# A change to a kernel

A Trainium2 kernel in raw Bass. Each change is traced through the code before it is run; then its result is given, and at the end why.

## The inputs

From the reference program:

~~~python
D_MODEL = 1024
BATCH = 1
SEQ = 256
DEPTH = 2
N_HEADS = 16
HEAD_DIM = D_MODEL // N_HEADS
Q_BLOCK = 128
POOL_WINDOWS = (2, 4, 8, 16)
N_POOL_GROUPS = len(POOL_WINDOWS)
POOL_CH = D_MODEL // N_POOL_GROUPS
N_EXPERTS = 32
N_EXPERT_GROUPS = 4
EXPERTS_PER_GROUP = N_EXPERTS // N_EXPERT_GROUPS
TOPK_GROUPS = 1
TOP_K = 2
D_FF_EXPERT = D_MODEL // 2
EXPERT_BLOCK = 256
N_MIXERS = 2
N_ATTN = (DEPTH + 1) // 2
N_POOL = DEPTH // 2
RMS_EPS = 1e-6
N_EVEN = (DEPTH + 1) // 2
N_ODD = DEPTH // 2
M_WIDTH = D_MODEL // 2
M_HEADS = 4
M_HEAD_DIM = M_WIDTH // M_HEADS
M_CONV = 4
QKV_BLOCK = 4
M_CHUNK = 64
S_WIDTH = D_MODEL // 2
S_GROUP = 16
S_GROUPS = S_WIDTH // S_GROUP
S_STATE = 64
DT_MIN = 1e-3
DT_MAX = 1e-1
IN_EVEN = 2 * M_WIDTH + S_WIDTH
MIX_EVEN = M_WIDTH + S_WIDTH
H_EXPAND = 128
H_HEADS = D_MODEL // H_EXPAND
H_WIDTH = H_HEADS * H_EXPAND
H_CHUNK = 64
IN_ODD = 4 * H_WIDTH
D_FF = -(-8 * D_MODEL // (3 * 256)) * 256
EPS = 1e-6
_drawn_inputs = setup_inputs
def setup_inputs(seed=0):
    out = dict(first_inputs(seed))
    for name, value in second_inputs(seed + 1).items():
        if name != "x":
            out[name + "_2"] = value
    return out
def setup_inputs(seed=0):
    import zlib
    import numpy as np
    out = dict(_drawn_inputs(seed))
    spreads = {}
    factors = {'ab_conv_b_2': 4.808,
     'ab_a_re_2': 200.0,
     'ab_b_glu_2': 27.221,
     'c_lb_raw_2': 7.749,
     'ab_a_im_2': 31.6,
     'ab_log_dt_2': 34.472,
     'ab_b_re_2': 43.696,
     'ab_b_im_2': 43.944,
     'ab_c_re_2': 43.12,
     'ab_c_im_2': 44.504}
    for name, (base, spread) in spreads.items():
        noise = np.random.default_rng([zlib.crc32(name.encode()), seed]).standard_normal(out[name].shape)
        drawn = base * np.exp(spread * noise) if base else spread * noise
        out[name] = __import__('jax').numpy.asarray(drawn.astype(out[name].dtype))
    for name, factor in factors.items():
        out[name] = (out[name] * factor).astype(out[name].dtype)
    return out
~~~

## The kernel

This version passes the check below. Parts that the changes do not touch are left out, as marked.

~~~python
from contextlib import ExitStack
import numpy as np
import concourse.bass as bass
from concourse import mybir
ALU = mybir.AluOpType
ACT = mybir.ActivationFunctionType
F32 = mybir.dt.float32
I32 = mybir.dt.int32
U32 = mybir.dt.uint32
AX = mybir.AxisListType
P = 128
D = 1024
S = 256
TT = S // P
KD = D // P
# ... lines 16 to 94 left out
    def add(self, key, source, k, n, loads=1, slot=None):
# ... lines 96 to 114 left out
def build_program(nc, A, out):
    with ExitStack() as ctx:
# ... lines 117 to 124 left out
        hT = sb("hT", [P, KD, S])
# ... lines 126 to 131 left out
        ps = ctx.enter_context(nc.psum_tensor("ps", [P, 8, 512], F32))
# ... lines 133 to 181 left out
        def release(pe):
            pe.drain().then_inc(weights_used, 1)
# ... lines 184 to 191 left out
        def keep_busy(pe, count, bank):
            for _ in range(count):
                pe.matmul(ps[:, bank, 0:S], const("upto"), consts[:, 0:S], start=True, stop=True, skip_group_check=True)
# ... lines 195 to 360 left out
        def s5_tables(pool):
            v = chain["pool"]
            R = S_PAIRS
            half_tmp = hT.rearrange("p k s -> p (k s)").rearrange("p (q s) -> p q s", q=S_PAIRS)
# ... lines 365 to 400 left out
        def condition(pe, layer, third, pair, first, last):
# ... lines 402 to 409 left out
            release(pe)
# ... lines 411 to 462 left out
        class norm_steps:
# ... lines 464 to 473 left out
            def turned_to(self, k, t):
                on_dve = k in self.BY_DVE
                at = (self.BY_DVE if on_dve else self.BY_ACT).index(k) * P
                return hT[:, k, t * P:(t + 1) * P], ps[:, self.bank + 2 * t + on_dve, at:at + P]
# ... lines 478 to 558 left out
        def attention():
# ... lines 560 to 591 left out
            def proj_pe(pe):
                for c in range(4):
                    w = ring.take(pe, ("attn_in", c))
                    for j in range(4):
                        n = 4 * c + j
                        bank_free(pe, n)
                        for k in range(KD):
                            ins = pe.matmul(ps[:, n % BANKS, 0:S], w[:, k, j * P:(j + 1) * P], hT[:, k, :],
                                            start=(k == 0), stop=(k == KD - 1))
                        ins.then_inc(p_ready, 1)
                    release(pe)
# ... lines 603 to 605 left out
                for c in range(4, 6):
                    w = ring.take(pe, ("attn_in", c))
                    for t in range(TT):
                        n = 16 + 2 * (c - 4) + t
                        bank_free(pe, n)
                        for k in range(KD):
                            ins = pe.matmul(ps[:, n % BANKS, :], hT[:, k, t * P:(t + 1) * P], w[:, k, :],
                                            start=(k == 0), stop=(k == KD - 1))
                        ins.then_inc(p_ready, 1)
                    release(pe)
# ... lines 616 to 619 left out
                for t in range(TT):
                    for k in range(KD):
                        ins = pe.matmul(ps[:, 20 % BANKS, t * 16:(t + 1) * 16], hT[:, k, t * P:(t + 1) * P], w[:, k, :],
                                        start=(k == 0), stop=(k == KD - 1))
                ins.then_inc(p_ready, 1)
                release(pe)
# ... lines 626 to 726 left out
            def heads_pe(pe):
# ... lines 728 to 740 left out
                for t in range(TT):
                    for c, w in enumerate(units):
# ... lines 743 to 748 left out
                        if t == TT - 1:
                            release(pe)
# ... lines 751 to 819 left out
        def experts(layer, lead):
# ... lines 821 to 888 left out
            def route_pe(pe):
                pe.wait_ge(router_loaded, 32)
                wait_h(pe, turns)
                for r in range(2):
                    for g in range(4):
                        ins = pe.matmul(ps[32 * g:32 * g + 32, 0, 0:S], router[:, 4 * r + g, :], hT[:, 4 * r + g, :],
# ... lines 895 to 903 left out
                keep_busy(pe, 9 if layer else 2, 0)
# ... lines 905 to 1116 left out
            def quads_pe(pe):
                pe.drain().then_inc(combined, 1)
                keep_busy(pe, 5, 0)
# ... lines 1120 to 1271 left out
            def quads_dve(dve):
# ... lines 1273 to 1317 left out
                def take_y(b, to, banks, first_y=False):
                    if first_y:
                        dve.wait_ge(gates_taken, rows[0][0])
                    dve.wait_ge(y_ready, 2 * b + (2 * i0 + 1))
                    dve.tensor_tensor(to[:, 0:512], ps[:, banks[0], :], gates[:, 1, 0:512], ALU.mult).then_inc(y_taken, 1)
                    dve.wait_ge(y_ready, 2 * b + (2 * i0 + 2))
                    dve.tensor_tensor(to[:, 512:1024], ps[:, banks[1], :], gates[:, 1, 512:1024], ALU.mult).then_inc(y_taken, 1)
                def quad(i, b, overflow=False, first=False):
# ... lines 1326 to 1331 left out
                    take_y(b, y, (BU, BG), first)
                def wide_quad(b):
# ... lines 1334 to 1343 left out
                    take_y(b, y, (BU, BG))
                    take_y(b + 1, y_b, (BXB, BXA))
# ... lines 1346 to 1350 left out
            def all_pe(pe):
                lead_pe(pe)
                norm.pe_turn(pe, 0)
                keep_busy(pe, 6, norm.bank + 2)
                norm.pe_turn(pe, 1)
                keep_busy(pe, 3, 0)
# ... lines 1357 to 1404 left out
        def pooling():
# ... lines 1406 to 1408 left out
            def channel(k):
                return hT[:, k, :], ps[:, 4 + k // 2, (k % 2) * S:(k % 2 + 1) * S], scale_cols[:, k:k + 1]
            def pe_(pe):
                keep_busy(pe, 10, 4)
# ... lines 1413 to 1423 left out
                for t in range(TT):
                    for g in range(4):
                        pe.wait_ge(*((pooled_act, 2 * (g // 2) + 2) if g % 2 else (pooled_dve, 2 * (g // 2) + 2)))
                        for k in range(2):
                            ins = pe.matmul(ps[:, 2 * (g // 2) + t, (g % 2) * 256:(g % 2 + 1) * 256],
                                            hT[:, 2 * g + k, t * P:(t + 1) * P], pool_w[:, 2 * g + k, :],
# ... lines 1430 to 1456 left out
        def final_norm():
            last = norm_steps(turn=False, x_at=new_x(), scaled=False)
            norm = norm_steps(col("norm_g_2", 0, 8), x_at=new_x())
            def pe_(pe):
                keep_busy(pe, 16, norm.bank)
# ... lines 1462 to 1489 left out
        def residual_norm(ready, n, scale_cols):
# ... lines 1491 to 1503 left out
            def turned_to(k, t):
                o = (k % 2) * S + t * P
                return hT[:, k, t * P:(t + 1) * P], ps[:, 4 + k // 2, o:o + P]
# ... lines 1507 to 1550 left out
            def pe_tile(pe, t):
                if scale_cols is None:
                    return
                if t:
                    pe.wait_ge(h_first, 8 * (turns + 1))
                    keep_busy(pe, 14, 4)
# ... lines 1557 to 1569 left out
        def project_out(tag, fT, n, scale_cols):
            pe_tile, act_, dve_ = residual_norm(block_ready, n, scale_cols)
            def pe_(pe):
                units = [ring.take(pe, (tag, c)) for c in range(2)]
                for t in range(TT):
                    for c, w in enumerate(units):
# ... lines 1576 to 1579 left out
                        if t == TT - 1:
                            release(pe)
# ... lines 1582 to 1586 left out
        def feed_forward(layer, scale_cols):
# ... lines 1588 to 1604 left out
            def pe_(pe):
                f = 0
                for c, n in chunks:
                    a = ring.take(pe, ("w1", c))
                    b = ring.take(pe, ("w3", c))
                    for j in range(n // P):
                        if f >= 8:
                            pe.wait_ge(act_ready, f0 + f - 7)
                        for i, w in enumerate((a, b)):
                            for k in range(KD):
                                ins = pe.matmul(ps[:, f % 8, i * S:(i + 1) * S], w[:, k, j * P:(j + 1) * P], hT[:, k, :],
# ... lines 1616 to 1626 left out
                for r, n in rows[:-2]:
# ... lines 1628 to 1631 left out
                    release(pe)
                units = [(r, n, ring.take(pe, ("w2", r))) for r, n in rows[-2:]]
                for t in range(TT):
                    for r, n, w in units:
                        for k in range(n):
                            down(w, r, k, t)
                        if t == TT - 1:
                            release(pe)
# ... lines 1640 to 1655 left out
        def mixer_ab():
# ... lines 1657 to 1659 left out
            ring.add(("glu",), A["ab_w_glu_2"][0].rearrange("(k p) n -> p k n", p=P), 4, 512, slot=1)
# ... lines 1661 to 1682 left out
            mixT = hT
            W = 3 * P
            flat_h = hT.rearrange("p k s -> p (k s)")
# ... lines 1686 to 1692 left out
            (tile_ready, tile_taken, spread_ready, conv_ready, conv_done, forget_step, b_ready, aT_ready, mT_ready, qk_ready,
             ex_ready, w_ready, num_ready, den_ready, num_taken, shift_ready, hn_ready, hn_act, hnT_ready, skipped) = (
                sem("ab_" + n) for n in (
                    "tile_ready", "tile_taken", "spread_ready", "conv_ready", "conv_done", "forget_step", "b_ready",
# ... lines 1697 to 1702 left out
            US, XM, Z0, QKV, VT, GATES, Z = 0, 4, 8, 9, 21, 23, 23
            QK, LG, NUM, GLU, Y = (4, 0), (5, 1), (6, 2), (3, 7, 0, 1), 7
            def bank(n):
                return ps[:, 4 + n % 3, :] if n < Z + 1 else ps[:, 4 + (n - Z) % 2, :]
            def all_pe(pe):
                def open_tile(n):
                    if n >= Z + 1:
                        pe.wait_ge(tile_taken, n - 1)
                    elif n >= 3:
                        pe.wait_ge(tile_taken, n - 2)
                    return bank(n)
                def project(w, j, n, ks=range(KD)):
                    o = open_tile(n) if ks[0] == 0 else bank(n)
                    for k in ks:
                        ins = pe.matmul(o[:, 0:S], w[:, k, j * P:(j + 1) * P], hT[:, k, :], start=(k == 0), stop=(k == KD - 1))
                    if k == KD - 1:
                        ins.then_inc(tile_ready, 1)
                def states(c):
                    pe.wait_ge(tile_taken, US + c + 1)
                    if c:
                        pe.wait_ge(bu_taken, c)
                    for q in range(4):
                        rows = slice(32 * q, 32 * q + 32)
                        for n in range(2):
                            ins = pe.matmul(ps[:, q, n * S:(n + 1) * S], BT[rows, n, c, :], usT[rows, c, :], start=True, stop=True)
                    ins.then_inc(bu_ready, 1)
                def outputs(c):
                    pe.wait_ge(x_ready, c + 1)
                    if c:
                        pe.wait_ge(y_taken, c)
                    for i, (n, part) in enumerate(((0, z[:, 0]), (1, z[:, 1]), (1, t_re), (0, t_im))):
                        for q in range(4):
                            ins = pe.matmul(ps[32 * q:32 * q + 32, Y, 0:S], CT[:, n, c, 32 * q:32 * q + 32], part[:, q, :],
                                            start=(i == 0), stop=(i == 3))
                    ins.then_inc(y_ready, 1)
                def scores(h):
                    qk, lg = ps[:, QK[h % 2], :], ps[:, LG[h % 2], :]
                    if h == 1:
                        pe.wait_ge(bu_taken, 4)
                    if h >= 2:
                        pe.wait_ge(w_ready, h - 1)
                    q, k = qkvT[:, h, :], qkvT[:, 4 + h, :]
                    pe.matmul(qk[:, 0:S], k[:, 0:P], q, start=True, stop=True)
                    pe.matmul(qk[:, S:W], k[:, P:S], q[:, P:S], start=True, stop=True)
                    head = ident[:, h:h + 1].to_broadcast([P, P])
                    pe.matmul(lg[:, 0:S], head, m_rows, start=True, stop=False)
                    pe.matmul(lg[:, 0:P], ident, const("mask_st"), start=False, stop=True)
                    pe.matmul(lg[:, S:W], head, m_rows[:, P:S], start=True, stop=False)
                    pe.matmul(lg[:, S:W], ident, const("mask_st"), start=False, stop=True).then_inc(qk_ready, 1)
                def mix(h):
                    pe.wait_ge(w_ready, h + 1)
                    if h >= 2:
                        pe.wait_ge(num_taken, h - 1)
                    o, w = ps[:, NUM[h % 2], :], weight[:, h % 2, :]
                    n = M_DIM + 1
                    pe.matmul(o[:, 0:n], w[:, 0:P], v_ext[:, 0, h, :], start=True, stop=True)
                    pe.matmul(o[:, 256:256 + n], w[:, P:S], v_ext[:, 0, h, :], start=True, stop=False)
                    pe.matmul(o[:, 256:256 + n], w[:, S:W], v_ext[:, 1, h, :], start=False, stop=True).then_inc(num_ready, 1)
                def glu(n, w):
                    for k in range(4):
                        ins = pe.matmul(ps[:, GLU[n], 0:S], w[:, k, n * P:(n + 1) * P], yT[:, k, :], start=(k == 0), stop=(k == 3))
                    ins.then_inc(glu_ready, 1)
                w = ring.take(pe, ("ab_in", 2))
                project(w, 0, US)
                project(w, 1, US + 1, range(KD // 2))
                states(0)
                project(w, 1, US + 1, range(KD // 2, KD))
                project(w, 2, US + 2)
                project(w, 3, US + 3)
                release(pe)
                w = ring.take(pe, ("ab_in", 0))
                project(w, 0, XM)
                states(1)
                project(w, 1, XM + 1)
                outputs(0)
                project(w, 2, XM + 2)
                project(w, 3, XM + 3)
                release(pe)
                w = ring.take(pe, ("ab_in", 1))
                project(w, 0, Z0)
                pe.wait_ge(spread_ready, 1)
                pe.wait_ge(conv_done, 1)
                for n in range(12):
                    which, c = divmod(n, 4)
                    source = xcT[:, c, :] if which < 2 else xm[:, c, PAD:PAD + S]
                    o = open_tile(QKV + n)
                    pe.matmul(o[:, 0:S], spread[:, which, c, :], source, start=True, stop=True).then_inc(tile_ready, 1)
                states(2)
                for t in range(TT):
                    o = open_tile(VT + t)
                    for c in range(4):
                        ins = pe.matmul(o[:, c * P:(c + 1) * P], xm[:, c, PAD + t * P:PAD + (t + 1) * P],
                                        spread[:, 2, c, :], start=True, stop=True)
# ... lines 1796 to 1821 stand in the diff
                ins.then_inc(mT_ready, 1)
                pe.wait_ge(tile_taken, Z + 4)
                scores(0)
                pe.wait_ge(forget_step, FLOOR)
                keep_busy(pe, 4, 6)
                for h in range(4):
                    if h < 3:
                        scores(h + 1)
                    else:
                        pe.wait_ge(num_taken, 2)
                        keep_busy(pe, 9, NUM[1])
                    mix(h)
                outputs(3)
# ... lines 1835 to 1841 stand in the diff
                    pe.wait_ge(hn_act, h + 1)
                    for t in range(TT):
# ... lines 1844 to 1850 stand in the diff
                def take_tile(n, o, i, f=ACT.Identity, scale=1.0):
                    act.wait_ge(tile_ready, n + 1)
                    act.activation(o, i, f, scale=scale).then_inc(tile_taken, 1)
                load_gain(act, 0, A["norm_g_2"][0, 1])
                for j in range(4):
                    take_tile(US + j, usT[:, j, :], bank(US + j)[:, 0:S])
                for j in range(4):
                    take_tile(XM + j, xm[:, j, PAD:PAD + S], bank(XM + j)[:, 0:S])
                take_tile(Z0, szT[:, 0, :], bank(Z0)[:, 0:S], ACT.Silu)
                act.wait_ge(conv_ready, 1)
                act.activation(xcT, conv, ACT.Silu).then_inc(conv_done, 1)
                for n in range(12):
                    take_tile(QKV + n, qkvT[:, n, :], bank(QKV + n)[:, 0:S], scale=M_DIM ** -0.5 if 4 <= n < 8 else 1.0)
                for t in range(TT):
                    take_tile(VT + t, v_ext[:, t, :, 0:M_DIM], bank(VT + t).rearrange("p (h d) -> p h d", h=4))
                act.wait_ge(conv_done, 1)
                for h in range(4):
                    ins = act.activation(conv[:, h, :], xcT[:, h, :], ACT.Identity, scale=col("ab_skip_2", h))
                ins.then_inc(skipped, 1)
                take_tile(GATES, pre, bank(GATES)[:, 0:16].rearrange("p (t n) -> p t n", t=TT))
                act.wait_ge(forget_step, ABS)
                act.activation(t3, t2, ACT.Exp).then_inc(exp_ready, 1)
                act.wait_ge(exp_ready, 2)
                act.activation(t2, t3, ACT.Ln, bias=1.0).then_inc(ln_ready, 1)
                for j in range(1, 4):
                    take_tile(Z + j, szT[:, j, :], bank(Z + j)[:, 0:S], ACT.Silu)
                def normalized(h):
                    act.wait_ge(den_ready, h + 1)
                    o = ps[:, NUM[h % 2], :].rearrange("p (t n) -> p t n", t=TT)
                    for t in range(TT):
                        ins = act.activation(h_tok[:, t, h, :], o[:, t, 0:M_DIM], ACT.Identity, scale=den[:, h, t, 1:2])
                    ins.then_inc(num_taken, 1)
                for h in range(4):
                    act.wait_ge(qk_ready, h + 1)
                    if h >= 2:
                        act.wait_ge(w_ready, h - 1)
                    lg = ps[:, LG[h % 2], :]
                    act.activation(expd[:, h % 2, 0:S], lg[:, 0:S], ACT.Exp, bias=a_tok[:, 0, h:h + 1])
                    act.activation(expd[:, h % 2, S:W], lg[:, S:W], ACT.Exp, bias=a_tok[:, 1, h:h + 1]).then_inc(ex_ready, 1)
                    if h == 0:
                        act.wait_ge(forget_step, FLOOR)
                        act.activation(m_tok, t1, ACT.Exp, scale=-1.0).then_inc(exp_ready, 1)
                    if h:
                        normalized(h - 1)
                normalized(3)
                act.wait_ge(y_taken, 4)
                act.activation(yT, yT, ACT.Gelu_apprx_tanh).then_inc(g_done, 1)
                act.wait_ge(var_ready, 1)
                act.activation(sd, sd, ACT.Sqrt).then_inc(sd_ready, 1)
                act.wait_ge(shift_ready, 1)
                for h in range(4):
                    o = h_tok[:, 1, h, :]
                    act.activation(o, o, ACT.Identity, scale=rstd[:, 1, h:h + 1], bias=shift[:, h:h + 1]).then_inc(hn_act, 1)
                for n in range(4):
                    act.wait_ge(glu_ready, n + 1)
                    act.activation(mixT[:, 4 + n, :], ps[:, GLU[n], 0:S], ACT.Sigmoid, bias=col("ab_b_glu_2", n)).then_inc(sig_ready, 1)
            def all_dve(dve):
                v = chain["dve"]
                def rotation(c):
                    return cosT[:, 4 * c:4 * c + 4, :], sinT[:, 4 * c:4 * c + 4, :]
                def turn_in(c, i):
                    co, si = rotation(c)
                    re, im = ps[:, 0:4, 0:S], ps[:, 0:4, S:2 * S]
                    if i == 0:
                        dve.wait_ge(bu_ready, c + 1)
                        if c:
                            dve.wait_ge(y_ready, c)
                    o, part, r = ((z[:, 0], re, co), (z[:, 1], im, co), (t_re, im, si), (t_im, re, si))[i]
                    ins = dve.tensor_tensor(o, part, r, ALU.mult)
                    if i == 3:
                        ins.then_inc(bu_taken, 1)
                def turned_in(c):
                    dve.wait_ge(bu_taken, c + 1)
                    dve.tensor_tensor(z[:, 0], z[:, 0], t_re, ALU.add)
                    v(dve.tensor_tensor(z[:, 1], z[:, 1], t_im, ALU.subtract))
                def scans(c, pairs):
                    for q in pairs:
                        decay = pc[:, 0, 4 * c + q:4 * c + q + 1].to_broadcast([P, S])
                        dve.tensor_tensor_scan(t_re[:, q, :], decay, z[:, 0, q, :], 0.0, ALU.mult, ALU.add)
                        ins = dve.tensor_tensor_scan(t_im[:, q, :], decay, z[:, 1, q, :], 0.0, ALU.mult, ALU.add)
                    v(ins)
                def turn_out(c):
                    co, si = rotation(c)
                    dve.tensor_tensor(z[:, 0], t_re, co, ALU.mult)
                    v(dve.tensor_tensor(z[:, 1], t_im, co, ALU.mult))
                    dve.tensor_tensor(t_re, t_re, si, ALU.mult)
                    dve.scalar_tensor_tensor(out=t_im, in0=t_im, scalar=-1.0, in1=si, op0=ALU.mult, op1=ALU.mult).then_inc(x_ready, 1)
                def take_y(c):
                    dve.wait_ge(y_ready, c + 1)
                    dve.scalar_tensor_tensor(out=yT[:, c, :], in0=usT[:, c, :], scalar=col("ab_d_2", c),
                                             in1=ps[:, Y, 0:S], op0=ALU.mult, op1=ALU.add).then_inc(y_taken, 1)
# ... lines 1942 to 1953 left out
                def forget():
                    dve.wait_ge(tile_taken, GATES + 1)
# ... lines 1956 to 1965 left out
                    dve.tensor_tensor(a_tok, pre[:, :, 0:4], b_tok, ALU.subtract).then_inc(forget_step, 1)
                def running_max():
                    dve.wait_ge(aT_ready, 1)
                    v(dve.tensor_copy(a_rows[0:4, :], ps[0:4, 6, 0:S]))
                    v(dve.tensor_tensor_scan(m_rows[0:4, :], ones[0:4, 0:1].to_broadcast([4, S]), a_rows[0:4, :], 0.0,
                                             ALU.mult, ALU.max))
                    dve.tensor_scalar(m_rows[0:4, :], m_rows[0:4, :], -1.0, None, ALU.mult).then_inc(forget_step, 1)
                def floor():
                    dve.wait_ge(mT_ready, 1)
                    dve.tensor_tensor(t1, b_tok, ps[:, 6, 0:2 * P].rearrange("p (t h) -> p t h", t=TT)[:, :, 0:4],
                                      ALU.subtract).then_inc(forget_step, 1)
                def weigh(h):
                    dve.wait_ge(ex_ready, h + 1)
                    if h >= 2:
                        dve.wait_ge(num_ready, h - 1)
                    dve.tensor_tensor(weight[:, h % 2, :], expd[:, h % 2, :], ps[:, QK[h % 2], 0:W], ALU.mult).then_inc(w_ready, 1)
                def finish(h):
                    dve.wait_ge(num_ready, h + 1)
                    if h == 0:
                        dve.wait_ge(exp_ready, 3)
                    o = ps[:, NUM[h % 2], :].rearrange("p (t n) -> p t n", t=TT)
                    d, r = den[:, h, :, 0], den[:, h, :, 1]
                    v(dve.tensor_copy(r, o[:, :, M_DIM]))
                    v(dve.scalar_tensor_tensor(out=d, in0=r, scalar=-1.0, in1=r, op0=ALU.mult, op1=ALU.max))
                    v(dve.tensor_tensor(d, d, m_tok[:, :, h], ALU.max))
                    dve.reciprocal(r, d).then_inc(den_ready, 1)
                def statistics(h):
                    dve.wait_ge(num_taken, h + 1)
                    for t in range(TT):
                        ins = dve.bn_stats(stats[:, t, h, :], h_tok[:, t, h, :])
                    v(ins)
                    for t in range(TT):
                        ins = dve.bn_aggr(mean_var[:, t, h, :], stats[:, t, h, :])
                    v(ins)
                def variances():
                    dve.tensor_scalar(sd, mean_var[:, :, :, 1], EPS, None, ALU.add).then_inc(var_ready, 1)
                def normed():
                    dve.wait_ge(sd_ready, 1)
                    v(dve.reciprocal(rstd, sd))
                    dve.scalar_tensor_tensor(out=shift, in0=mean_var[:, 1, :, 0], scalar=-1.0, in1=rstd[:, 1, :],
                                             op0=ALU.mult, op1=ALU.mult).then_inc(shift_ready, 1)
                    for h in range(4):
                        dve.tensor_scalar(h_tok[:, 0, h, :], h_tok[:, 0, h, :], mean_var[:, 0, h, 0:1], rstd[:, 0, h:h + 1],
                                          ALU.subtract, ALU.mult).then_inc(hn_ready, 1)
                def mlstm_out():
                    dve.wait_ge(skipped, 1)
                    for h in range(4):
                        dve.wait_ge(hnT_ready, h // 2 + 1)
                        v(dve.scalar_tensor_tensor(out=conv[:, h, :], in0=ps[:, 4 + h // 2, (h % 2) * S:(h % 2 + 1) * S],
                                                   scalar=col("ab_mh_gain_2", h), in1=conv[:, h, :], op0=ALU.mult, op1=ALU.add))
                        dve.tensor_tensor(mixT[:, h, :], conv[:, h, :], szT[:, h, :], ALU.mult)
                def glu_out(n):
                    dve.wait_ge(sig_ready, n + 1)
                    dve.tensor_tensor(mixT[:, 4 + n, :], yT[:, n, :], mixT[:, 4 + n, :], ALU.mult)
                dve.memset(xm[:, :, 0:PAD], 0.0)
                dve.memset(m_rows, 0.0)
                v(dve.memset(v_ext[:, :, :, M_DIM:M_DIM + 1], 1.0))
                dve.wait_ge(ab_loads, 80)
                for n in range(3):
                    shape = [P, 4, 32, 4]
                    ins = dve.tensor_tensor(spread[:, n, :, :].rearrange("p c (n e) -> p c n e", e=4),
                                            const("quads").rearrange("p (a n) -> p a n", a=1).rearrange("p a (n e) -> p a n e", e=4).to_broadcast(shape),
                                            quad_w[:, n, :, :].unsqueeze(2).to_broadcast(shape), ALU.mult)
                ins.then_inc(spread_ready, 1)
                for i in range(4):
                    turn_in(0, i)
                turned_in(0)
                scans(0, range(4))
                turn_out(0)
                for n in range(2):
                    convolve(n)
                take_y(0)
                for i in range(4):
                    turn_in(1, i)
                for n in range(2, 4):
                    convolve(n)
                turned_in(1)
                scans(1, range(4))
                turn_out(1)
                take_y(1)
# ... lines 2046 to 2063 stand in the diff
                finish(0)
                scans(3, range(2, 4))
                weigh(2)
                finish(1)
                turn_out(3)
                weigh(3)
                finish(2)
                for h in range(2):
                    statistics(h)
                finish(3)
                take_y(3)
                for h in range(2, 4):
# ... lines 2076 to 2085 stand in the diff
            project_out("ab_out", mixT, 0, col("norm_g_2", 16, 8))
        def mixer_c():
            n0 = len(ring.units)
            UNIT_ORDER = (2, 3, 0, 1, 4, 5, 6, 7)
            for c in UNIT_ORDER:
                ring.add(("c_in", c), columns(A["c_w_in_2"][0], 512 * c, 512), KD, 512)
            for c in range(2):
                ring.add(("c_out", c), columns(A["c_w_out_2"][0], 512 * c, 512), KD, 512)
            stream.append(stream_units(n0, len(ring.units)))
            take = carve(0, 17 * 1024)
            qT, kT, v_tok, gT, b = (take(8, S), take(8, S), take(TT, D), take(8, S), take(8, S))
            e_in, e_state, e_intra = (take(8, S) for _ in range(3))
            lb, lb1, p0, p1, pm = (take(8) for _ in range(5))
            b_last, decay = take(8, 4), take(8, 4)
            restart = take(S)
            ready, taken_a, taken_d, lb_in, lb_exp = (sem("c_" + n) for n in ("proj_ready", "taken_act", "taken_dve", "lb_in", "lb_exp"))
            tiles = [("f", n) for n in range(8)] + [("q", n) for n in range(8)] + \
                    [("i", n) for n in range(4)] + [("g", n) for n in range(8)]
            by_act = [n for n, (kind, _) in enumerate(tiles) if kind != "i"]
            by_dve = [n for n, (kind, _) in enumerate(tiles) if kind == "i"]
            def wait_bank(pe, n):
                if n >= 8:
                    m = n - 8
                    if m in by_act:
                        pe.wait_ge(taken_a, by_act.index(m) + 1)
                    else:
                        pe.wait_ge(taken_d, by_dve.index(m) + 1)
            def proj_pe(pe):
                n = 0
                for c in UNIT_ORDER:
                    w = ring.take(pe, ("c_in", c))
                    if c in (4, 5):
                        for t in range(TT):
                            wait_bank(pe, n)
                            for k in range(KD):
                                ins = pe.matmul(ps[:, n % 8, :], hT[:, k, t * P:(t + 1) * P], w[:, k, :],
                                                start=(k == 0), stop=(k == KD - 1))
                            ins.then_inc(ready, 1)
                            n += 1
                    else:
                        for j in range(4):
                            wait_bank(pe, n)
                            for k in range(KD):
                                ins = pe.matmul(ps[:, n % 8, 0:S], w[:, k, j * P:(j + 1) * P], hT[:, k, :],
                                                start=(k == 0), stop=(k == KD - 1))
                            ins.then_inc(ready, 1)
                            n += 1
                    release(pe)
                wait_bank(pe, n)
                keep_busy(pe, 4, n % 8)
            def proj_act(act):
                load_gain(act, 2, A["norm_g_2"][1, 1])
                act.wait_ge(lb_in, 1)
                act.activation(p0, p0, ACT.Exp)
                act.activation(p1, p1, ACT.Exp).then_inc(lb_exp, 1)
                def evict(n):
                    kind, i = tiles[n]
                    act.wait_ge(ready, n + 1)
                    o, f = {"q": (qT, ACT.Silu), "f": (kT, ACT.Sigmoid), "g": (gT, ACT.Silu)}[kind]
                    act.activation(o[:, i, :], ps[:, n % 8, 0:S], f).then_inc(taken_a, 1)
                for n in by_act[:16]:
                    evict(n)
                act.wait_ge(decayed, 1)
                for half in range(2):
                    hs = slice(4 * half, 4 * half + 4)
                    act.activation(e_in[:, hs, :], b[:, hs, :], ACT.Ln).then_inc(log_ready, 1)
                act.wait_ge(b_ready, 1)
                act.activation(e_in, b, ACT.Exp)
                act.activation(decay, b_last, ACT.Exp).then_inc(e_ready, 1)
                act.wait_ge(d_ready, 1)
                act.activation(e_state, b, ACT.Exp, scale=-1.0).then_inc(e_ready, 1)
                act.activation(e_intra, b, ACT.Exp).then_inc(e_ready, 1)
                for n in by_act[16:]:
                    evict(n)
            log_ready, b_ready, e_ready, d_ready, decayed = (
                sem("c_" + n) for n in ("log_ready", "b_ready", "e_ready", "d_ready", "decayed"))
            chunks = "p h (c s) -> p h c s"
            def proj_dve(dve):
                v = chain["dve"]
                v(dve.memset(restart, 1.0))
# ... lines 2166 to 2223 left out
            def heads_pe(pe):
# ... lines 2225 to 2263 left out
                keep_busy(pe, 2, 7)
# ... lines 2265 to 2320 left out
            def out_dve(dve):
# ... lines 2322 to 2328 left out
                for bank in range(4):
                    dve.wait_ge(oT_ready, bank + 1)
                    dve.tensor_tensor(hT[:, 2 * bank:2 * bank + 2, :], ps[:, bank, :].rearrange("p (k s) -> p k s", k=2),
# ... lines 2332 to 2335 left out
            def out_pe(pe):
                keep_busy(pe, 9, 0)
# ... lines 2338 to 2345 left out
            project_out("c_out", hT, 2, col("norm_g_2", 48, 8))
# ... lines 2347 to 2416 left out
~~~

## The check

Each version is built for the chip and then run in the instruction-level simulator with its race detector on. The run must end, and the outputs must be finite and agree with the reference within bounds. A version can fail by a data race, a semaphore race, a deadlock, NaN or inf, wrong values, a read of memory that it has not written, or a refusal by the build. The simulator fills memory that was never written with NaN and refuses most reads of bytes that still belong to an earlier tile.

## Change 1, to the kernel above

~~~diff
--- before.py
+++ after.py
@@ -1796,26 +1796,30 @@
                     ins.then_inc(tile_ready, 1)
                 outputs(1)
                 pe.wait_ge(tile_taken, VT)
-                o = open_tile(GATES)
+                o, beside = open_tile(GATES), open_tile(Z + 1)
                 for t in range(TT):
                     for n in range(12):
                         ins = pe.matmul(o[:, 8 * t:8 * t + 8], qkvT[:, n, t * P:(t + 1) * P], w_if[:, n, :],
                                         start=(n == 0), stop=(n == 11))
+                        if t and n == 11:
+                            ins.then_inc(tile_ready, 1)
+                        if n % 3 == 2:
+                            k = 4 * t + n // 3
+                            ins = pe.matmul(beside[:, 0:S], w[:, k, P:2 * P], hT[:, k, :], start=(k == 0), stop=(k == KD - 1))
                 ins.then_inc(tile_ready, 1)
-                project(w, 1, Z + 1)
                 states(3)
+                for j in range(2, 4):
+                    project(w, j, Z + j)
+                release(pe)
+                outputs(2)
                 pe.wait_ge(forget_step, LOG_FORGET)
                 pe.matmul(ps[:, 6, 0:4], const("upto"), t1[:, 0, :], start=True, stop=True)
                 pe.matmul(ps[:, 6, 4:8], ones, t1[:, 0, :], start=True, stop=False)
                 pe.matmul(ps[:, 6, 4:8], const("upto"), t1[:, 1, :], start=False, stop=True).then_inc(b_ready, 1)
-                project(w, 2, Z + 2)
                 pe.wait_ge(forget_step, SUMS)
                 for t in range(TT):
                     ins = pe.transpose(ps[0:4, 6, t * P:(t + 1) * P], a_tok[:, t, :], ident)
                 ins.then_inc(aT_ready, 1)
-                project(w, 3, Z + 3)
-                release(pe)
-                outputs(2)
                 pe.wait_ge(forget_step, MAX)
                 for t in range(TT):
                     ins = pe.transpose(ps[:, 6, t * P:(t + 1) * P], m_rows[:, t * P:(t + 1) * P], ident)
@@ -1835,7 +1839,7 @@
                 w = ring.take(pe, ("glu",))
                 keep_busy(pe, 3, GLU[0])
                 pe.wait_ge(g_done, 1)
-                for n in range(3):
+                for n in range(2):
                     glu(n, w)
                 for h in range(4):
                     pe.wait_ge(hn_ready, h + 1)
@@ -1844,7 +1848,8 @@
                         ins = pe.transpose(ps[:, 4 + h // 2, (h % 2) * S + t * P:(h % 2) * S + (t + 1) * P], h_tok[:, t, h, :], ident)
                     if h % 2:
                         ins.then_inc(hnT_ready, 1)
-                glu(3, w)
+                for n in range(2, 4):
+                    glu(n, w)
                 release(pe)
                 keep_busy(pe, 4, 6)
             def all_act(act):
@@ -2046,18 +2051,18 @@
                 for i in range(4):
                     turn_in(2, i)
                 turned_in(2)
+                scans(2, range(4))
                 forget()
-                scans(2, range(4))
+                turn_out(2)
                 log_forget()
-                turn_out(2)
+                take_y(2)
                 sums()
+                turn_in(3, 0)
                 running_max()
-                take_y(2)
-                for i in range(4):
+                for i in range(1, 4):
                     turn_in(3, i)
-                    if i == 0:
-                        floor()
                 turned_in(3)
+                floor()
                 weigh(0)
                 scans(3, range(2))
                 weigh(1)
@@ -2076,10 +2081,9 @@
                     statistics(h)
                 variances()
                 normed()
-                for n in range(3):
+                mlstm_out()
+                for n in range(4):
                     glu_out(n)
-                mlstm_out()
-                glu_out(3)
             stage(all_pe, all_act, all_dve)
             scratch_used = 4 * len(programs["pe"])
             stream.append(lambda sp: sp.wait_ge(stage_done, scratch_used))
~~~

### Trace

1. The diff, hunk by hunk.
- PE gates: `open_tile(Z + 1)` is opened beside GATES. The eight matmuls of tile Z+1 are interleaved with the 24 gate matmuls, with `tile_ready` on two instructions.
- PE order: `states(3)`, tiles Z+2 and Z+3, `release`, `outputs(2)`, and only then the forget-gate steps on bank 6.
- PE tail: `glu(0)`, `glu(1)`, head transposes, then `glu(2)`, `glu(3)` (banks 3, 7, 0, 1).
- DVE middle: `scans(2)`, `forget`, `turn_out(2)`, `log_forget`, `take_y(2)`, `sums`, `turn_in(3,0)`, `running_max`, `turn_in(3,1..3)`, `turned_in(3)`, `floor`.
- DVE tail: `mlstm_out` before all four `glu_out`.

2. Gate tile numbers. GATES = 23 gives bank 4 + 23 % 3 = 6 and waits `tile_taken` 21. Z+1 = 24 fails `n < Z + 1`, so its bank is 4 + 1 % 2 = 5, and it waits `tile_taken` 23. Bank 5 last held tile 22 (22 % 3 = 1), the second VT tile, and 23 takes mean tiles 0 to 22 have been read. Can the earlier wait block? ACT takes tile 22 before GATES, needing only `tile_ready` 23, already issued. That cannot block.

3. Interleaving. For t = 0, n = 2, 5, 8, 11 give k = 0 to 3; for t = 1 they give k = 4 to 7. `start` falls on k = 0 and `stop` on k = 7. Is a partial sum cleared by the other group's start? The Trainium skill's PSUM page says a first matmul clears written-bits only in its own 2 KiB bank, on the quadrants it writes. Gates are in bank 6 and `beside` in bank 5. Inside bank 6 the t = 1 start comes after the t = 0 group is complete, on other columns. Both sums survive.

4. Counts. At t = 1, n = 11 the gate matmul raises `tile_ready` to 24; k = 7 of `beside` follows, and the final `ins.then_inc` raises it to 25. ACT's `take_tile(GATES)` waits 24 and `take_tile(Z + 1)` waits 25. `w` is still unit ("ab_in", 1), and `w[:, k, P:2 * P]` is what `project(w, 1, ...)` read. The removed call's wait lives in `open_tile`. Data and counts agree.

5. `states(3)` waits `tile_taken` 4 and `bu_taken` 3. The third increment is `turn_in(2, 3)`, which needs `bu_ready` 3 and `y_ready` 2, both from PE instructions before the gates. This is satisfied.

6. Z+2 and Z+3 ahead of the forget steps: could ACT and PE wait on each other? Z+2 (25) uses bank 4 and waits 24, the GATES take. Z+3 (26) uses bank 5 and waits 25, the take of Z+1. ACT reaches that take after `forget_step` ABS, its own Exp and its own Ln. ABS comes from DVE `forget`, which waits only `tile_taken` 24 in its printed line, after `scans(2)`. Nothing there needs LOG_FORGET or `outputs(2)`. The second `exp_ready` count has an increment not printed; ACT's place for it is unaltered. The unprinted body of `forget` is only moved past `scans(2)`. No cycle appears in the printed lines.

7. `outputs(2)` waits `x_ready` 3 and `y_taken` 2. DVE runs `turn_out(2)` right after `forget`, and `take_y(1)` is earlier. PE then waits LOG_FORGET; DVE `log_forget` follows `turn_out(2)`, and ACT's Ln needs no PE work after the gates. DVE `take_y(2)` waits `y_ready` 3, which PE raises before it waits on LOG_FORGET. PE next raises `b_ready`, presumably for `sums` (its first lines are left out), and waits SUMS. The two orders mesh.

8. From SUMS on: PE raises `aT_ready`, then waits MAX. DVE runs `turn_in(3, 0)`, needing `bu_ready` 4 and `y_ready` 3, both earlier on PE, then `running_max`. PE transposes `m_rows`, raises `mT_ready`, waits `tile_taken` 27 (Z+3 was projected long before) and issues `scores(0)` into banks 4 and 5. `floor` waits `mT_ready`, and PE waits FLOOR before `keep_busy(pe, 4, 6)`. `scores(1)` waits `bu_taken` 4, now raised before `floor`. The order ABS, LOG_FORGET, SUMS, MAX, FLOOR on `forget_step` is kept.

9. Bank 6 as a conflict. The PE `upto` matmul writes it after LOG_FORGET; ACT's gate read ended by `tile_taken` 24, which PE already met for Z+2. PE's later writes wait SUMS and MAX, after the DVE reads, and `scores(0)` leaves bank 6 alone while `floor` reads. Every reader is fenced.

10. Bytes of `z` and `t_re`. The Vector page warns that a same-engine read after a write needs a semaphore. `turned_in(2)` ends in `v(...)` before `scans(2)`, and `scans` ends in `v(ins)` before `forget` and `turn_out(2)`, the pairing used for chunks 0 and 1. `turn_in(3, 0)` overwrites `z[:, 0]`, which `outputs(2)` reads; its `y_ready` 3 wait covers that. `turn_in(3, 2)` and `(3, 3)` come later still. `turned_in(3)` ends in a chain wait before `floor` and `scans(3)`. These are ordered.

11. `floor` writes `t1`. PE read `t1` before `b_ready`, and ACT's Exp of `t1` waits FLOOR. `weigh(0)` waits `ex_ready` 1, which ACT raises before it waits FLOOR. This closes.

12. `release` moved earlier: does a refill overwrite weights in use? It follows `project(w, 3, ...)`, the last use of the unit, and `release` is a drain. The next take is ("glu",). No reader is left behind.

13. The PE tail. `glu(2)` into bank 0 and `glu(3)` into bank 1 replace `QK[1]` and `LG[1]`; `mix(3)` waited `w_ready` 4, after `weigh(3)` read bank 0 and after ACT's `ex_ready` 4 read of bank 1. The heads need `hn_ready` and `hn_act`, raised before ACT waits on any `glu_ready`. DVE `mlstm_out` waits `hnT_ready`, raised after only `glu(0)` and `glu(1)`. ACT's sigmoid 2 then waits for the heads, and DVE's `glu_out(2)` waits for it. There is no cycle.

14. The removed ordering. Formerly `glu_out(0)` waited `sig_ready` 1, so ACT had finished all four `hn_act` steps before `mlstm_out` wrote `mixT[:, 0, :]`. Now `hnT_ready` 1 implies only `hn_act` 2, with ACT perhaps still on heads 2 and 3 reading `h_tok`, `rstd` and `shift`. Does `hT` hold any of them? `flat_h` carves something from `hT` in lines left out. PE transposes of `h_tok` for heads 2 and 3 were already unordered with `mlstm_out`'s first writes, so `h_tok` there would have clashed before. For `rstd` and `shift` the placement is not printed. `conv`, `szT` and banks 4 and 5 are covered by `skipped`, by the Z takes and by `hnT_ready`.

15. Weighing. Waits and counts close on every printed path, and no bank is opened before its reader has finished. The riskiest printed access is the interleaved write of `beside` in bank 5, closed by `pe.wait_ge(tile_taken, n - 1)` at 23. The remaining doubt is the unseen `flat_h` carving in step 14. A pass is expected.

Verdict before the run: it passes the check (chance of passing: 86 in 100).

### Result

The version passed the check.

## Why change 1 passed

A near version failed with a data race:

~~~text
PsumBankConflict: PSUM bank conflict (core 0): DVE READ(ps) and the earlier PE WRITE(ps) both use PSUM bank 7, partitions 0-31, and nothing orders them: the earlier instruction is PE instruction #3256 and engine DVE is only synchronized with PE instructions through #3248.
Prior Instruction I-4724 :  PE Matmult out=[dt.float32@ps_set+3584:[[4096, 128], [1, 256]]] in=[dt.float32@consts_set:[[2288, 128], [1, 256]], dt.float32@consts_set+268:[[2288, 128], [1, 128]]] start_tensor_calc=True stop_tensor_calc=True tile_size=(128, 128) tile_position=(0, 0) 
[cut]
~~~

From that version to this one (the hunks that bear on the fault; one other is left out):

~~~diff
--- before.py
+++ after.py
@@ -1797,26 +1797,28 @@
                 outputs(1)
                 pe.wait_ge(tile_taken, VT)
-                o = open_tile(GATES)
+                o, beside = open_tile(GATES), open_tile(Z + 1)
                 for t in range(TT):
                     for n in range(12):
                         ins = pe.matmul(o[:, 8 * t:8 * t + 8], qkvT[:, n, t * P:(t + 1) * P], w_if[:, n, :],
                                         start=(n == 0), stop=(n == 11))
-                        if n % 3 == 2 and n < 11:
-                            keep_busy(pe, 1, 7)
+                        if t and n == 11:
+                            ins.then_inc(tile_ready, 1)
+                        if n % 3 == 2:
+                            k = 4 * t + n // 3
+                            ins = pe.matmul(beside[:, 0:S], w[:, k, P:2 * P], hT[:, k, :], start=(k == 0), stop=(k == KD - 1))
                 ins.then_inc(tile_ready, 1)
-                project(w, 1, Z + 1)
                 states(3)
+                for j in range(2, 4):
+                    project(w, j, Z + j)
+                release(pe)
+                outputs(2)
                 pe.wait_ge(forget_step, LOG_FORGET)
                 pe.matmul(ps[:, 6, 0:4], const("upto"), t1[:, 0, :], start=True, stop=True)
                 pe.matmul(ps[:, 6, 4:8], ones, t1[:, 0, :], start=True, stop=False)
                 pe.matmul(ps[:, 6, 4:8], const("upto"), t1[:, 1, :], start=False, stop=True).then_inc(b_ready, 1)
-                project(w, 2, Z + 2)
-                outputs(2)
                 pe.wait_ge(forget_step, SUMS)
                 for t in range(TT):
                     ins = pe.transpose(ps[0:4, 6, t * P:(t + 1) * P], a_tok[:, t, :], ident)
                 ins.then_inc(aT_ready, 1)
-                project(w, 3, Z + 3)
-                release(pe)
                 pe.wait_ge(forget_step, MAX)
                 for t in range(TT):
~~~

The delicate spot is the work that PE issues between the gate matmuls, since it needs a bank that no other engine is reading. Here it is tile Z+1, number 24, written to bank 5. `open_tile(Z + 1)` runs `pe.wait_ge(tile_taken, n - 1)`, that is 23, so ACT has finished tile 22, the last user of bank 5.

The near version put `keep_busy(pe, 1, 7)` there, with no wait of its own. Bank 7 is `Y`: `outputs(1)` writes it and raises `y_ready` to 2, and DVE's `take_y(1)` waits only for that 2 before it reads `ps[:, Y, 0:S]`. PE can already be writing filler. The message fits: the PE write lies at element offset 3584 = 7 × 512, its operands come from `consts`, and DVE is ordered only through #3248, not #3256. The DVE read is likely `take_y(1)`; the message does not name it.

In this version PE's next bank 7 write is `outputs(2)`, which waits `y_taken` 2. The deciding rule is in the message and in the PSUM skill page: two engines may not use one bank and quadrant unordered. On a chip the near version would risk a collision (not run).

The trace in hindsight. The forecast was right. Step 2 decided it: tile 24 goes to bank 5 behind `tile_taken` 23, and step 7's `y_taken` 2 keeps `outputs(2)` behind `take_y(1)` in bank 7.

Step 13 is false in "The heads need `hn_ready` and `hn_act`, raised before ACT waits on any `glu_ready`": only `hn_act` is. DVE raises `hn_ready` in `normed`, after `shift_ready`, and ACT may already be waiting by then. There is still no cycle, since `normed` does not wait on `glu_ready`.

Steps 6, 7, 9, 10 and 14 lean in part on left-out lines. The pass settles, for the simulator, step 14's doubt over the `flat_h` carving.

To carry over. When filler or other PE work is placed between matmuls, check which engine may still be reading the target PSUM bank and which wait precedes the write; a semaphore raised by an earlier matmul does not order that reader against later PE writes.
